# A change to a kernel

A Trainium2 kernel in raw Bass. Each change is traced through the code before it is run; then its result is given, and at the end why.

## The inputs

From the reference program:

~~~python
D_MODEL = 2048
BATCH = 1
SEQ = 256
DEPTH = 1
DEC_BATCH = 8
DEC_SEQ = 4
PAST_LEN = 2048
PAGE_SIZE = 128
CONV_WIDTH = D_MODEL // 2
CONV_K = 3
POOL_WIDTH = D_MODEL // 2
POOL_WINDOWS = (2, 4, 8, 16)
N_POOL_GROUPS = 4
POOL_GROUP = POOL_WIDTH // N_POOL_GROUPS
POOL_STATE = 15
CHUNK = 128
GMLP_WIDTH = D_MODEL // 2
GMLP_HEAD = 128
GMLP_HEADS = GMLP_WIDTH // GMLP_HEAD
N_BRANCH = 3
IN_COLS = 3 * CONV_WIDTH + POOL_WIDTH + 2 * GMLP_WIDTH + N_BRANCH * D_MODEL
N_GROUPS_MOE = 4
EXP_PER_GROUP = 4
N_EXPERTS = N_GROUPS_MOE * EXP_PER_GROUP
TOP_K = 2
D_FF_EXPERT = D_MODEL // 4
EPS = 1e-6
kernel_name = 'hybrid_conv_pool_gmlp_hmoe_step'
_drawn_inputs = setup_inputs
def setup_inputs(seed: int = 0) -> dict:
    key = jax.random.key(seed)
    ks = jax.random.split(key, 32)
    f32 = jnp.float32
    def nrm(k, shape, scale=1.0):
        return jax.random.normal(k, shape, f32) * scale
    D = D_MODEL
    return {
        'x_prompt': nrm(ks[0], (BATCH, SEQ, D)),
        'x_sample': nrm(ks[1], (DEC_BATCH, DEC_SEQ, D)),
        'c_prompt': nrm(ks[2], (BATCH, D)),
        'c_sample': nrm(ks[3], (DEC_BATCH, D)),
        'state_conv': nrm(ks[4], (DEPTH, DEC_BATCH, CONV_K - 1, CONV_WIDTH)),
        'state_pool': nrm(ks[5], (DEPTH, DEC_BATCH, POOL_STATE, POOL_WIDTH)),
        'w_ada': nrm(ks[6], (DEPTH, D, 6 * D), 0.2 * D ** -0.5),
        'b_ada': nrm(ks[7], (DEPTH, 6 * D), 0.01),
        'g_norm1': 1.0 + nrm(ks[8], (DEPTH, D), 0.05),
        'w_in': nrm(ks[9], (DEPTH, D, IN_COLS), D ** -0.5),
        'conv_w': nrm(ks[10], (DEPTH, CONV_K, CONV_WIDTH), CONV_K ** -0.5),
        'pool_w': nrm(ks[11], (DEPTH, N_POOL_GROUPS, POOL_GROUP, POOL_GROUP), POOL_GROUP ** -0.5),
        'pool_scale': 1.0 + nrm(ks[12], (DEPTH, POOL_WIDTH), 0.1),
        'g_v': 1.0 + nrm(ks[13], (DEPTH, GMLP_WIDTH), 0.05),
        'w_s': nrm(ks[14], (DEPTH, GMLP_HEADS, CHUNK, CHUNK), CHUNK ** -0.5),
        'b_s': 1.0 + nrm(ks[15], (DEPTH, GMLP_HEADS, CHUNK), 0.1),
        'w_br': nrm(ks[16], (DEPTH, N_BRANCH, CONV_WIDTH, D), CONV_WIDTH ** -0.5),
        'w_o': nrm(ks[17], (DEPTH, D, D), D ** -0.5),
        'g_norm2': 1.0 + nrm(ks[18], (DEPTH, D), 0.05),
        'w_rg': nrm(ks[19], (DEPTH, D, N_GROUPS_MOE), D ** -0.5),
        'b_rg': nrm(ks[20], (DEPTH, N_GROUPS_MOE), 0.01),
        'w_re': nrm(ks[21], (DEPTH, D, N_EXPERTS), D ** -0.5),
        'b_re': nrm(ks[22], (DEPTH, N_EXPERTS), 0.01),
        'w_gate': nrm(ks[23], (DEPTH, N_EXPERTS, D, D_FF_EXPERT), D ** -0.5),
        'w_up': nrm(ks[24], (DEPTH, N_EXPERTS, D, D_FF_EXPERT), D ** -0.5),
        'w_down': nrm(ks[25], (DEPTH, N_EXPERTS, D_FF_EXPERT, D), D_FF_EXPERT ** -0.5),
        'g_final': 1.0 + nrm(ks[26], (D,), 0.05),
    }
def setup_inputs(seed=0):
    import zlib
    import numpy as np
    out = dict(_drawn_inputs(seed))
    spreads = {}
    factors = {'b_ada': 2.971,
     'pool_scale': 4.403,
     'b_s': 4.389,
     'g_norm2': 4.323,
     'b_rg': 8.0,
     'b_re': 8.0}
    for name, (base, spread) in spreads.items():
        noise = np.random.default_rng([zlib.crc32(name.encode()), seed]).standard_normal(out[name].shape)
        drawn = base * np.exp(spread * noise) if base else spread * noise
        out[name] = __import__('jax').numpy.asarray(drawn.astype(out[name].dtype))
    for name, factor in factors.items():
        out[name] = (out[name] * factor).astype(out[name].dtype)
    return out
~~~

## The kernel

This version passes the check below. Parts that the changes do not touch are left out, as marked.

~~~python
from contextlib import ExitStack
import concourse.bass as bass
from concourse import mybir
from concourse.bass import ds
F32 = mybir.dt.float32
F32R = mybir.dt.float32r
I32 = mybir.dt.int32
ALU = mybir.AluOpType
ACT = mybir.ActivationFunctionType
AX_X = mybir.AxisListType.X
P = 128
D = 2048
KT = D // P
# ... lines 14 to 16 left out
T = TP + TS
# ... lines 18 to 20 left out
WT = W // P
NPAR = 4
PST = 15
HALF = 8
NSPL = 3
NE, EPG, NG = 16, 4, 4
NR = NG + NE
FF = D // 4
FT = FF // P
CAP = 64
# ... lines 31 to 36 stand in the diff
KB = 1024
SQ_BEFORE = 5
ADA1_BLOCKS = 8
ADA_CHUNKS = 4
# ... lines 41 to 56 left out
class Tally:
# ... lines 58 to 61 left out
    def loop_from(self, n, reg, per):
        self.at, self.reg, self.per, self.k = n, reg, per, 0
# ... lines 64 to 76 left out
def build(nc, x_in, c_in, conv_in, pool_in, par_in, inv_in, w_ada, w_mix, w_gt, w_br, w_o, pool_w, w_s, b_s,
          w_r, b_r, w_gate, w_up, w_down, y_out, conv_out, pool_out, v_out):
    ctx = ExitStack()
    with ctx:
# ... lines 81 to 96 left out
        BANK_OF = (5, 6, 7, 4, 0, 2, 3, 5, 6, 7, 4, 5)
# ... lines 98 to 107 left out
        dring = [at(f"dring{k}", 8 * KB * k, [P, D]) for k in range(12)]
# ... lines 109 to 129 left out
        x1, = region(o_y, o_p, ("x1", [P, KT, T], F32))
        h2, = region(o_y + 2 * KT * T * 4, o_p, ("h2", [P, KT, T], F32))
        thi, tlo = region(o_h, o_y, ("thi", [P, 2, D], F32R), ("tlo", [P, 2, D], F32R))
        sq4, = region(o_h, o_y, ("sq4", [P, KT, T], F32))
        o_x1 = o_y + KT * T * 4
        third, ylo, oh3, prompt_rows, sample_rows = region(
# ... lines 136 to 144 left out
        wr, mod, par, ident, ones, tri, iota, sel, sel2, w4, br, valid, lg, mk, cb, rk, sc, rnd, cbg, wS = region(
            o_p, o_end, *lasting)
        sg = at("sg", o_p, [P, FF])
        hidT = at("hidT", o_p, [P, FT, 2 * CAP])
# ... lines 149 to 152 left out
        sT = [sT0, sT1]
# ... lines 154 to 156 left out
        a1, a2, v_var, v_rs, v_t = region(
# ... lines 158 to 166 left out
        oh, yhi = region(o_q, o_end, ("oh", [P, 3, EPG * CAP], F32R), ("yhi", [P, D], F32R))
        early = [at("early0", o_x1 + size([P, D]), [P, 4, 512]), at("early1", o_q + size([P, 3, EPG * CAP]), [P, 4, 512])]
        bank_g = ctx.enter_context(nc.psum_tensor("bank_g", [P, 4, 512], F32))
        bank_y = ctx.enter_context(nc.psum_tensor("bank_y", [P, 4, 512], F32))
        bank = [bank_g[:, k, :] for k in range(4)] + [bank_y[:, k, :] for k in range(4)]
        R_VAR, R_STD, R_RS, R_TMP, R_MAX, R_EQ, R_FIRST, R_ONE = 0, 1, 2, 3, 4, 9, 29, 34
        R_LEFT, R_MAX2, R_FIRST2, R_ONE2, R_GRP, R_ARG, R_EXP, R_W1, R_W2, R_DEN = 54, 70, 74, 78, 94, 98, 106, 114, 118, 122
        def sem(name):
            return ctx.enter_context(nc.semaphore(name))
        x_loaded, c_loaded, par_loaded, mixpar_loaded, x1_loaded = (
            sem(n) for n in ("x_loaded", "c_loaded", "par_loaded", "mixpar_loaded", "x1_loaded"))
        slot_loaded = [sem(f"slot_loaded{k}") for k in range(12)]
# ... lines 179 to 192 left out
        sums_done, pool_mm, vtr_done, mix_mm = (sem(n) for n in ("sums_done", "pool_mm", "vtr_done", "mix_mm"))
        logit_sums, logits_done, htr_done, rank_done = (sem(n) for n in ("logit_sums", "logits_done", "htr_done", "rank_done"))
        gath_done, tr_done, st_done, scat_done, moe_used = (
            sem(n) for n in ("gath_done", "tr_done", "st_done", "scat_done", "moe_used"))
        sq_ready, std_ready, part_ready, hh_ready, hi_ready = (
            sem(n) for n in ("sq_ready", "std_ready", "part_ready", "hh_ready", "hi_ready"))
# ... lines 199 to 202 left out
        xg_a, gu_saved, sg_ready, st_ready, yhi_ready = (
            sem(n) for n in ("xg_a", "gu_saved", "sg_ready", "st_ready", "yhi_ready"))
        dch, var_ready, mod_ready, h_ready, hl_ready, lo_ready, rs_ready = (
            sem(n) for n in ("dch", "var_ready", "mod_ready", "h_ready", "hl_ready", "lo_ready", "rs_ready"))
        vn_ready, vtok_d, yc_ready, merged_ready, ml_ready, x1_ready, tlo_ready, sq15_ready = (
            sem(n) for n in ("vn_ready", "vtok_d", "yc_ready", "merged_ready", "ml_ready", "x1_ready", "tlo_ready", "sq15_ready"))
        exp_in, mk_ready, rounds_ready, oh_ready, gc_ready, xg_d, hid_ready, ylo_ready, acc_ready, round_ready, y_ready = (
            sem(n) for n in ("exp_in", "mk_ready", "rounds_ready", "oh_ready", "gc_ready", "xg_d", "hid_ready",
                             "ylo_ready", "acc_ready", "round_ready", "y_ready"))
        hidt_ready, ws_ready, pads_ready = sem("hidt_ready"), sem("ws_ready"), sem("pads_ready")
        sums4_ready, diag_ready, gf_ready, last_rs = (sem(n) for n in ("sums4_ready", "diag_ready", "gf_ready", "last_rs"))
# ... lines 214 to 217 left out
        pch, consts, masked, ya_ready, d_ready, ybs_ready, ycs_ready, sqs_ready, hs_ready, yp_ready = (
            sem(n) for n in ("pch", "consts", "masked", "ya_ready", "d_ready", "ybs_ready", "ycs_ready", "sqs_ready",
                             "hs_ready", "yp_ready"))
        def first_unit(u):
            h, t = u // FIRST, u % FIRST
            src = first_raw[:, u] if u < NSPL else mixw[t // 2][:, HALF * (t % 2):HALF * (t % 2 + 1), :]
# ... lines 224 to 252 left out
        def _(sp):
# ... lines 254 to 260 left out
            for k in range(8):
                sp.dma_start(ring8[k][:], ada_src(slice(4 * (k // 4), 4 * (k // 4) + 1), k % 4))\
                    .then_inc(slot_loaded[k], 16)
            def first_load(u):
                src, loaded, _, _, _ = first_unit(u)
# ... lines 266 to 270 left out
                sp.dma_start(src, w_mix[t, :, HALF * h:HALF * (h + 1), :]).then_inc(loaded, 16)
            for u in range(NSPL):
                first_load(u)
            for k in range(8):
                sp.wait_ge(ada_used, k + 1)
                blk = 1 + 4 * (k // 4)
                sp.dma_start(ring8[k][:], ada_src(slice(blk, blk + 1), k % 4)).then_inc(slot_loaded[k], 16)
            def ada_late(n, j):
# ... lines 279 to 281 left out
                elif j < 2:
                    sp.wait_ge(sums_done, 1)
# ... lines 284 to 322 left out
            def ada_load(i, a):
                sp.wait_ge(ada_used, i * SET_CHUNKS + (ADA1_USED + a - 1))
                j, h = a // 2, a % 2
                for b in range(2):
                    src = w_ada[ds(i * 2 + (ADA1_BLOCKS + b), 1), j:j + 1, :, 2 * h:2 * h + 2, :]
# ... lines 328 to 363 left out
            def pair_load(n, c, by=3):
                k = (c + by) % 12
                e = ds(n * 2 + c % 2, 1)
                if c < GU_CHUNKS:
                    sp.dma_start(ring8[k][:], gate_up(n, c)).then_inc(slot_loaded[k], 16)
# ... lines 369 to 374 stand in the diff
                pair_load(0, c)
            sp.wait_ge(merged_ready, KT + 1)
            sp.dma_start(x1[:], x_in).then_inc(x1_loaded, 16)
            sp.wait_ge(ml_ready, 4)
            for c in (3, 4):
                pair_load(0, c)
            for s in range(3):
                wo_load(1, s)
            pair_load(0, 5)
            sp.dma_start(early[0][:], gate_up(0, 12)).then_inc(early_loaded[0], 16)
            with sp.Fori(2, 5) as v:
# ... lines 386 to 388 left out
            for f in range(13, KT):
                sp.wait_ge(lo_ready, WO_BASE + 2 * f + 2)
                pair_load(0, 9 + f % 3)
            sp.wait_ge(w_used, ALL_HALVES + NSPL)
            for c in (6, 7, 8):
                pair_load(0, c)
            sp.wait_ge(mk_ready, 1)
            sp.dma_start(early[1][:], gate_up(0, 13)).then_inc(early_loaded[1], 16)
            for c in range(14, PAIR_CHUNKS):
                sp.wait_ge(moe_used, c + 1 - 14)
                pair_load(0, c, 1)
# ... lines 400 to 422 stand in the diff
            sp.wait_ge(v_stored, 16)
            for k in range(2):
                sp.wait_ge(pst_stored[k], 16 * WT // 2)
        @block.gpsimd
        def _(gp):
# ... lines 428 to 457 left out
            for f in range(WT):
# ... lines 459 to 476 left out
                gp.tensor_tensor(yl, bg, yh.bitcast(F32), ALU.subtract).then_inc(ya_ready, 1)
# ... lines 478 to 490 left out
                src, src_s, bufs = pp[:], ps_[:], [pa, pb_]
                for k in range(n):
# ... lines 493 to 498 left out
                    src, src_s = dst, dst_s
# ... lines 500 to 505 left out
                gp.tensor_tensor(p_s, mean_s[:, :, 16:20], ps_[:, :, 16:20], ALU.subtract).then_inc(d_ready, 1)
# ... lines 507 to 512 left out
            for f in range(WT):
# ... lines 514 to 517 left out
                gp.tensor_tensor(ysp[:, 4 * f + 2, :], proj[:, 4 * f + 2, :],
                                 ysp[:, 4 * f + 3, :].bitcast(F32), ALU.subtract).then_inc(ybs_ready, 1)
            gp.wait_ge(v_stored, 16)
            gp.wait_ge(vtr_done, 6)
            for f in range(WT):
# ... lines 523 to 525 left out
                gp.tensor_tensor(ysp[:, 5 * WT + f, :], proj[:, 5 * WT + f, :],
                                 ysp[:, 4 * WT + f, :].bitcast(F32), ALU.subtract).then_inc(ycs_ready, 1)
# ... lines 528 to 542 left out
            for f in range(KT):
                gp.wait_ge(x1_ready, 3 + f + 1)
                gp.tensor_tensor(h2[:, f, TP:T].rearrange("p (b l) -> p b l", l=NL), x1[:, f, TP:T].rearrange("p (b l) -> p b l", l=NL),
                                 a2[:, f, 1:NSEQ].unsqueeze(2).broadcast_to([P, NB, NL]), ALU.mult).then_inc(xa_sample, 1)
                if f < KT - 1:
                    chain.link(gp.tensor_tensor(sqt[:] if f else sqs[:], x1[:, f, :], x1[:, f, :], ALU.mult))
                    if f:
                        last = gp.tensor_tensor(sqs[:], sqs[:], sqt[:], ALU.add)
                        chain.link(last) if f < KT - 2 else last.then_inc(sqs_ready, 1)
            for q in range(BATCHES):
                gp.wait_ge(sq_ready, SQ_BEFORE + q + 1)
# ... lines 554 to 563 stand in the diff
            act.sem_inc(sig_ready, 3)
            for s in from_one["scalar"]:
                act.sem_inc(s, 1)
            def split_hi(unit):
                src, loaded, value, u, b = unit
                act.wait_ge(loaded, value)
                act.wait_ge(w_used, u + 1)
                act.activation(wh[:, b], src, ACT.Copy).then_inc(hi_ready, 1)
            def root(n):
                act.wait_ge(var_ready, n)
                act.activation(v_rs[:], v_var[:], ACT.Sqrt).then_inc(std_ready, 1)
            def save_part(n, used=None):
                act.wait_ge(ada_used, n * 4 + 4 if used is None else used)
                act.wait_ge(ada_sel, n + 1)
                act.activation(part[:], bank[6][:], ACT.Copy).then_inc(part_ready, 1)
# ... lines 579 to 585 left out
            for q in range(4):
                act.activation(sq1[:, 4 * q:4 * q + 4, :], xa[:, 4 * q:4 * q + 4, :], ACT.Square).then_inc(sq_ready, 1)
            root(1)
            def h_heads(q):
                modulate(xa, a1, SH1, q, q + 1)
                act.wait_ge(hp_ready, q + 1)
                act.activation(hh[:, 4 * q:4 * q + 4, :], xa[:, 4 * q:4 * q + 4, :], ACT.Copy).then_inc(hh_ready, 1)
            def first_of(u):
                return first_unit(u) if u < 2 * FIRST else mix_unit(FIRST_IT, u - 2 * FIRST)
            def save_first(t):
                act.wait_ge(w_used, t + 1 + NSPL)
                act.activation(partial[:, t, :], bank[t % MIX_RING][:, 0:T], ACT.Copy).then_inc(first_saved, 1)
# ... lines 598 to 624 left out
            def mix_step(it, s, unit):
                split_hi(unit(it, 2 * s + 3))
                act.wait_ge(w_used, it * 12 + (2 * s + 2 + NSPL))
                act.activation(proj[:, ds(it * MIX_RING + s, 1), :].rearrange("p a t -> p (a t)"),
                               bank[s][:, 0:T], ACT.Copy).then_inc(tile_saved, 1)
# ... lines 630 to 639 left out
            for s in range(MIX_RING):
                mix_step(MIX_IT - 1, s, mix_then_gates)
                if s == 0:
                    for f in range(WT):
                        act.wait_ge(pool_mm, f + 1)
                        act.activation(proj[:, 4 * f + 2, :], bank[6 + f % 2][:, 0:T], ACT.Copy,
                                       scale=par[:, C_PS + f:C_PS + f + 1]).then_inc(yb_ready, 1)
# ... lines 647 to 650 left out
                    act.activation(vsq[:], proj[:, 4 * WT:5 * WT, :], ACT.Square).then_inc(sq_ready, 1)
# ... lines 652 to 655 left out
            def merged_heads(q):
                act.wait_ge(merged_ready, 4 * q + 4 + 1)
                act.activation(mh[:, 4 * q:4 * q + 4, :], merged[:, 4 * q:4 * q + 4, :], ACT.Copy).then_inc(mh_ready, 1)
# ... lines 659 to 680 left out
            act.activation(v_rs[:, TP:T].rearrange("p (b l) -> p b l", l=NL),
                           bank[3][:, 1:NSEQ].unsqueeze(2).broadcast_to([P, NB, NL]), ACT.Copy).then_inc(shx_ready, 1)
            for f in range(KT):
# ... lines 684 to 687 left out
                act.activation(h2[:, f, 0:TP], x1[:, f, 0:TP], ACT.Copy, scale=a2[:, f, 0:1]).then_inc(xa_prompt, 1)
# ... lines 689 to 695 left out
            act.activation(lgp[:], bank[4][:, 0:T], ACT.Copy).then_inc(lgp_ready, 1)
            act.wait_ge(var_ready, 3)
            act.activation(rt[:, :, R_STD:R_STD + 1], rt[:, :, R_VAR:R_VAR + 1], ACT.Sqrt).then_inc(std_ready, 1)
            def take(u):
# ... lines 700 to 703 left out
                if t_ == 2:
                    last = act.activation(third[0:2 * TS, 512 * q:512 * q + 512], b[0:2 * TS, :], ACT.Copy, scale=r[0:2 * TS, :])
                else:
                    last = act.activation(thi[:, t_, 512 * q:512 * q + 512], b, ACT.Copy, scale=r)
                last.then_inc(thi_ready, 1)
# ... lines 709 to 715 stand in the diff
                    act.wait_ge(gath_done, i * 8 + (2 * q + 1) + 1)
                    act.activation(xg[:, 4 * q:4 * q + 2, :], bank[7 if first and q == 0 else 2].rearrange("p (a n) -> p a n", a=2), ACT.Copy)\
                        .then_inc(xg_a, 1)
                    if first and q == 0:
                        act.wait_ge(exp_in, 1)
                        act.activation(rt[:, :, R_EXP:R_EXP + 8], rt[:, :, R_ARG:R_ARG + 8], ACT.Exp).then_inc(exp_ready, 1)
                    if first and q == 1:
                        for u in (9, 10, 11):
                            take(u)
                for p in range(2):
                    m1 = i * 2 + (p + 1)
                    act.wait_ge(moe_used, m1 * PAIR_CHUNKS - (PAIR_CHUNKS - GU_CHUNKS))
                    act.activation(sg[:], bank[0][:], ACT.Silu).then_inc(sg_ready, 1)
                    act.wait_ge(st_done, m1 + 1)
# ... lines 730 to 754 stand in the diff
            dve.sem_inc(x1_ready, 3)
            dve.sem_inc(ylo_ready, 4)
            dve.sem_inc(acc_ready, BATCHES)
            for s in from_one["vector"]:
                dve.sem_inc(s, 1)
            def tt(out, a, b, op):
                return dve.tensor_tensor(out, a, b, op)
            def split_lo(unit):
                src, _, _, u, b = unit
                dve.wait_ge(hi_ready, u + 1)
                tt(wl[:, b], src, wh[:, b].bitcast(F32), ALU.subtract).then_inc(lo_ready, 1)
# ... lines 766 to 799 left out
            dve.wait_ge(sums_done, 1)
# ... lines 801 to 803 left out
            def h_quarter(q):
# ... lines 805 to 810 left out
                tt(hl[:, sl, :], xa[:, sl, :], hh[:, sl, :].bitcast(F32), ALU.subtract).then_inc(hl_ready, 1)
# ... lines 812 to 839 left out
            for s in range(MIX_RING):
                for k in (2 * s + 3, 2 * s + 4):
                    split_lo(mix_then_gates(MIX_IT - 1, k))
                if s == 1:
                    dve.wait_ge(sums_done, 2)
# ... lines 845 to 863 left out
            def merged_rests(q):
                dve.wait_ge(mh_ready, q + 1)
                sl = slice(4 * q, 4 * q + 4)
                tt(ml[:, sl, :], merged[:, sl, :], mh[:, sl, :].bitcast(F32), ALU.subtract).then_inc(ml_ready, 1)
# ... lines 868 to 909 left out
            for f in range(KT):
# ... lines 911 to 914 left out
                if f < 4:
                    dve.wait_ge(sh_hi, f + 1)
                    to = third[96:96 + NSEQ, 512 * f:512 * f + 512]
                    tt(to, bank[4 + f][96:96 + NSEQ, :], to.bitcast(F32), ALU.subtract).then_inc(sh_lo, 1)
                if f == 4:
                    dve.wait_ge(shl_done, 1)
                    tt(shl[:], bank[3][:, T:T + 96].rearrange("p (t e) -> p t e", e=32)[:, :, 0:NR],
                       br[:].unsqueeze(1).broadcast_to([P, 3, NR]), ALU.add).then_inc(shl_ready, 1)
            dve.wait_ge(x1_ready, 3 + KT)
            tt(lgp[:], x1[:, KT - 1, :], x1[:, KT - 1, :], ALU.mult).then_inc(sq15_ready, 1)
# ... lines 925 to 945 left out
            def rest(u):
# ... lines 947 to 951 left out
                dve.scalar_tensor_tensor(to, bank[BANK_OF[u]][rows, :], rt[rows, t_, R_RS:R_RS + 1], head.bitcast(F32),
                                         ALU.mult, ALU.subtract).then_inc(tlo_ready, 1)
# ... lines 954 to 967 left out
            tt(by4(mk[:]), by4(col(R_EQ, NE)), each4(col(R_GRP, NG), NG), ALU.mult).then_inc(mk_ready, 1)
            chain.link(tt(col(R_ARG, NG), lg[:, :, 0:NG], wide(col(R_MAX), NG), ALU.subtract))
            tt(col(R_ARG + NG, NG), col(R_MAX2, NG), col(R_MAX + 1, NG), ALU.subtract).then_inc(exp_in, 1)
# ... lines 971 to 979 left out
            def weigh(four):
                dve.tensor_copy(cbg[:], cb[:, :, four]).then_inc(cbg_ready, 1)
            def one_hot(four):
                tt(oh[:].rearrange("p t (e c) -> p t e c", e=EPG),
                   iota[:].unsqueeze(1).unsqueeze(1).broadcast_to([P, 3, EPG, CAP]),
                   rk[:, :, four].unsqueeze(3).broadcast_to([P, 3, EPG, CAP]), ALU.is_equal).then_inc(oh_ready, 1)
            one_hot(slice(0, EPG))
            dve.tensor_scalar(rk[:, :, NE:NE + EPG], rk[:, :, 0:EPG], -float(CAP), None, ALU.add)
            rest(2)
            rest(3)
            rest(4)
            def count_rounds():
                dve.tensor_scalar(sc[:, 0, 1:6], iota[:, 0:5], float(CAP), None, ALU.mult)
# ... lines 993 to 1000 stand in the diff
                chain.link(dve.tensor_scalar(col(R_W1, NG), col(R_EXP + NG, NG), 1.0, None, ALU.add))
                chain.link(tt(col(R_W1, NG), col(R_W1, NG), wide(col(R_DEN), NG), ALU.mult))
                chain.link(dve.reciprocal(col(R_W1, NG), col(R_W1, NG)))
                chain.link(tt(col(R_W2, NG), col(R_W1, NG), col(R_EXP + NG, NG), ALU.mult))
                chain.link(tt(best, best, each4(col(R_W1, NG), NG), ALU.mult))
                chain.link(tt(second, second, each4(col(R_W2, NG), NG), ALU.mult))
                chain.link(tt(best, best, second, ALU.add))
# ... lines 1008 to 1017 stand in the diff
                tt(four_seqs(scaled[:]), four_seqs(b[:, :, TP:T]),
                   mod[:, GT2 + 4 * q:GT2 + 4 * q + 4, 1:NSEQ].unsqueeze(3).broadcast_to([P, 4, NB, NL]), ALU.mult)\
                    .then_inc(dch, 1)
                for k in range(4):
                    f = 4 * q + k
                    dve.scalar_tensor_tensor(x1[:, f, 0:TP], b[:, k, 0:TP], mod[:, GT2 + f, 0:1], x1[:, f, 0:TP],
# ... lines 1024 to 1030 stand in the diff
                save_gather(0)
                if first:
                    for u in (5, 6):
                        rest(u)
                    count_rounds()
                    combine()
                    rest(7)
                    rest(8)
                for p in range(2):
                    m1 = i * 2 + (p + 1)
                    total = i * (2 * BATCHES) + p * BATCHES
                    idle = first and p == 0
                    for q in range(3):
                        if p == 0:
                            save_gather(q + 1)
                        if idle and q == 0:
# ... lines 1047 to 1053 stand in the diff
                    for h in range(2):
                        c = T + 2 * p + h
# ... lines 1056 to 1093 stand in the diff
            dve.tensor_scalar(lc(0), bank_g[:, 1, 0:3], 1.0 / (32 * D), EPS, ALU.mult, ALU.add).then_inc(var_ready, 1)
            dve.wait_ge(std_ready, 4)
            chain.link(dve.reciprocal(lc(6), lc(3)))
            chain.link(dve.scalar_tensor_tensor(lc(9), lc(6), -0.5, lc(6), ALU.mult, ALU.mult))
            chain.link(tt(lc(9), lc(9), lc(0), ALU.mult))
# ... lines 1099 to 1109 stand in the diff
            pe.sem_inc(scat_done, BATCHES)
            for s in from_one["tensor"]:
                pe.sem_inc(s, 1)
            mm = pe.matmul
            def sums(src, n, b, q_of):
                for f in range(n):
                    if f % q_of == 0:
                        sums.quarter += 1
                        pe.wait_ge(sq_ready, sums.quarter)
                    last = mm(bank[b][:, 0:T], ones[:], src[:, f, :], start=f == 0, stop=f == n - 1)
                last.then_inc(sums_done, 1)
# ... lines 1121 to 1234 left out
            for h in range(WT):
# ... lines 1236 to 1242 left out
                mm(b[:, TP:T], vtok[0:TS, 2, P * h:P * h + P], bd[:, h, :], start=True, stop=True).then_inc(mix_mm, 1)
# ... lines 1244 to 1246 left out
            def branch(ot, n):
                pe.wait_ge([ya_ready, ybs_ready, ycs_ready][n], [WT, 2 * WT, 2 * WT][n])
                first = ysp[:, 0:4 * WT, :].rearrange("p (f k) t -> p k f t", k=4)
# ... lines 1250 to 1277 left out
            def shifts():
                pe.wait_ge(merged_ready, KT + 1)
                for f in range(KT):
                    c = f % 4
                    last = mm(bank[3][32 * c:32 * c + 32, 0:NSEQ], wr[:, f, :], mod[:, SH2 + f, :], start=f < 4, stop=f >= KT - 4,
                              tile_position=(0, 32 * c))
# ... lines 1284 to 1296 left out
                                  start=True, stop=True, **({} if n == P else {"tile_position": (0, n * d)}))
                return last
            def logits(q):
                for c in range(4):
# ... lines 1301 to 1303 left out
                    mm(bank[4][32 * c:32 * c + 32, 0:T], wr[:, f, :], h2[:, f, :], start=q == 0, stop=q == 3 and c > 0,
                       tile_position=(0, 32 * c))
            for f in range(KT):
# ... lines 1307 to 1314 left out
                if f == 0:
                    pe.wait_ge(shx_ready, 1)
                    by_token(v_rs, T, NR, bank[3]).then_inc(shl_done, 1)
# ... lines 1318 to 1323 left out
            def turn(units):
                for u in units:
# ... lines 1326 to 1328 left out
                    before = [v for v in range(u) if BANK_OF[v] == BANK_OF[u]]
# ... lines 1330 to 1338 left out
                                      start=True, stop=True, **({} if n == P else {"tile_position": (0, TS * d)}))
# ... lines 1340 to 1343 left out
            mm(bank[4][0:32, 0:T], sumrow[:], sqs[:], start=False, stop=False, tile_position=(0, 0))
            pe.wait_ge(sq15_ready, 1)
            mm(bank[4][0:32, 0:T], sumrow[:], lgp[:], start=False, stop=True, tile_position=(0, 0)).then_inc(logit_sums, 1)
# ... lines 1347 to 1352 left out
            marks = mk[:].rearrange("p t e -> p (t e)")
            mm(bank[1][:, 0:3 * NE], tri[:], marks, start=True, stop=False)
            mm(bank[1][:, NE:3 * NE].rearrange("p (t e) -> p t e", e=NE), ones[:],
               mk[:, 0:1, :].broadcast_to([P, 2, NE]), start=False, stop=False)
# ... lines 1357 to 1368 stand in the diff
                    piece_read((2, 6, 7, 10)[q])
                if q:
                    pe.wait_ge(xg_a, i * 4 + q)
                    pe.wait_ge(xg_d, i * 4 + q)
                else:
                    pe.wait_ge(st_ready, i * 2 + 1)
                    pe.wait_ge(ws_ready, i * 2 + 1)
                def to(d):
                    return bank[((7, 4) if first and q == 0 else (2, 3))[d // 2]][:, 256 * (d % 2):256 * (d % 2) + 256], P * (4 * q + d)
                for d in range(4):
                    out, f0 = to(d)
                    if first and q == 0 and d == 2:
# ... lines 1381 to 1388 left out
                for d in range(4):
                    out, f0 = to(d)
# ... lines 1391 to 1393 left out
            def chunk_wait(m, c, by=3):
                k = (c + by) % 12
                pe.wait_ge(slot_loaded[k], m * 32 + (16 * (c // 12 + 1) + slot_uses(k)))
                return k
            def early_chunks():
                for h in range(2):
                    pe.wait_ge(early_loaded[h], 16)
                    pe.sem_inc(slot_loaded[1 + h], 16)
                return early
            def third_rows(i):
                pe.wait_ge(oh_ready, i + 1)
                pe.wait_ge(hid_ready, i * 2 + 1)
                for t_ in range(3):
# ... lines 1407 to 1413 stand in the diff
                    piece_read(4)
                for p in range(2):
                    m = i * 2 + p
                    total = i * (2 * BATCHES) + p * BATCHES
                    idle = first and p == 0
                    slots = [slice(CAP * (2 * p + h), CAP * (2 * p + h) + CAP) for h in range(2)]
                    pe.wait_ge(hid_ready, m + 1)
                    for c in range(4):
                        for b in range(2):
                            if idle and 4 * c + 2 * b == 12:
                                held = early_chunks()
                            else:
                                held = [ring8[chunk_wait(m, 4 * c + 2 * b + h, 1 if idle and c == 3 else 3)] for h in range(2)]
                            for k in range(4):
# ... lines 1428 to 1430 left out
                                done = [mm(bank[b][CAP * h:CAP * h + CAP, :], xg[:, kt, slots[h]], held[h][:, k, :],
                                           start=kt == 0, stop=kt == KT - 1, tile_position=(0, CAP * h)) for h in range(2)]
                            for last in done:
                                last.then_inc(moe_used, 1)
                        if idle and c == 1:
                            turn((9, 10, 11))
                        if p == 0 and c < 3:
                            gather(i, c + 1, first)
# ... lines 1439 to 1445 stand in the diff
                    pair = slice(2 * CAP * p, 2 * CAP * (p + 1))
                    for t_, (c0, n) in enumerate(TT):
                        mm(bank[3][:, c0:c0 + n], oh[:, t_, pair].bitcast(F32), ident[:, 0:n], start=True, stop=True)
                    for t_ in range(3):
# ... lines 1450 to 1462 stand in the diff
                            done = [mm(bank_y[CAP * h:CAP * h + CAP, b, :], hidT[:, c, CAP * h:CAP * h + CAP],
                                       held[h][:, 512 * b:512 * b + 512], start=c == 0, stop=c == FT - 1,
                                       tile_position=(0, CAP * h)) for h in range(2)]
                        for last in done:
# ... lines 1467 to 1480 stand in the diff
                    pe.wait_ge(sq_ready, SQ_BEFORE + f // 4 + 1)
                last = mm(bank_g[32 * c:32 * c + 32, 0, 0:T], ones[:, 0:32], sq4[:, f, :], start=f < 4, stop=f >= KT - 4,
                          tile_position=(0, 32 * c))
            last.then_inc(sums_done, 1)
            pe.wait_ge(sums4_ready, 1)
            for t_, (c0, n) in enumerate(TT):
                last = mm(bank_g[0:n, 1, t_:t_ + 1], sums4[:, c0:c0 + n], ones[:, 0:1], start=True, stop=True)
            last.then_inc(sums_done, 1)
            pe.wait_ge(diag_ready, 1)
            for t_, (c0, n) in enumerate(TT):
                last = mm(bank_g[:, 2, c0:c0 + n], ones[0:n, :], diag[0:n, t_, 0:n], start=True, stop=True)
            last.then_inc(sums_done, 1)
# ... lines 1493 to 1499 left out
     pool_scale, g_v, w_s, b_s, w_br, w_o, g_norm2, w_rg, b_rg, w_re, b_re, w_gate, w_up, w_down, g_final) = (
# ... lines 1501 to 1542 left out
~~~

## The check

Each version is built for the chip and then run in the instruction-level simulator with its race detector on. The run must end, and the outputs must be finite and agree with the reference within bounds. A version can fail by a data race, a semaphore race, a deadlock, NaN or inf, wrong values, a read of memory that it has not written, or a refusal by the build. The simulator fills memory that was never written with NaN and refuses most reads of bytes that still belong to an earlier tile. The race detector takes semaphore waits and drains, with what follows from them, as order. Queue order serves between TensorE's matmuls and transposes, except in the row-tile case below; on another engine it does not order a compute instruction's write after an earlier compute instruction's read, whatever the distance. It also counts as data races, when nothing orders them, two engines on one PSUM bank and 32-partition quadrant, reads included; two matmuls from different row tiles of one tiling mode into one bank and quadrant; and two Pool instructions in which different Q7 cores both read or both write the same 16 partitions, the cores being counted from each operand's start partition. A wait on an engine's compute instruction covers its earlier compute instructions. Most reads of SBUF or PSUM bytes last written under another tensor's name are refused, padding included.

## Change 1, to the kernel above

~~~diff
--- before.py
+++ after.py
@@ -31,6 +31,7 @@
 NPAIR = NE // 2
 PAIR_CHUNKS = 24
 GU_CHUNKS = 16
+ROUND_CHUNKS = NPAIR * PAIR_CHUNKS
 BATCHES = 4
 EPS = 1e-6
 BIG = 3.0e38
@@ -369,6 +370,16 @@
                 else:
                     src = w_down[e].rearrange("a (k p) n -> p (a k) n", p=P)
                     sp.dma_start(dring[k][:], src[:, (c - GU_CHUNKS) // 2, :]).then_inc(slot_loaded[k], 16)
+            def end_load(c):
+                k = (c + 3) % 12
+                j = (c - GU_CHUNKS) // 2
+                src = w_down[2 * (NPAIR - 1) + c % 2].rearrange("(k p) n -> p k n", p=P)
+                if j < 2:
+                    sp.dma_start(dring[k][:].rearrange("p (k n) -> p k n", k=2), src[:, 2 * j:2 * j + 2, 0:1024])\
+                        .then_inc(slot_loaded[k], 16)
+                else:
+                    sp.dma_start(dring[k][:].rearrange("p (k n) -> p k n", k=4), src[:, :, 512 * j:512 * j + 512])\
+                        .then_inc(slot_loaded[k], 16)
             sp.wait_ge(lo_ready, WO_BASE)
             sp.wait_ge(ada_used, 32 + 4 * KT)
             for c in range(3):
@@ -400,23 +411,29 @@
             for c in range(PAIR_CHUNKS):
                 sp.wait_ge(moe_used, PAIR_CHUNKS + c + 1 - (10 if c < 10 else 14 if c < 12 else 12))
                 pair_load(1, c)
-            with sp.Fori(2, NPAIR) as n:
+            with sp.Fori(2, NPAIR - 1) as n:
                 for c in range(PAIR_CHUNKS):
                     sp.wait_ge(moe_used, n * PAIR_CHUNKS + (c + 1 - 12))
                     pair_load(n, c)
             sp.wait_ge(rounds_ready, 1)
-            rounds = sp.value_load(rnd[0:1, 0:1], min_val=1, max_val=-(-T // CAP))
-            with sp.If(rounds > 1):
-                with sp.Fori(1, rounds) as r:
-                    with sp.Fori(0, NPAIR) as n:
+            again = sp.value_load(rnd[0:1, 2:3], min_val=0, max_val=-(-T // CAP) - 1)
+            with sp.If(again > 0):
+                with sp.Fori(0, again) as r:
+                    for c in range(PAIR_CHUNKS):
+                        sp.wait_ge(moe_used, r * ROUND_CHUNKS + ((NPAIR - 1) * PAIR_CHUNKS + c + 1 - 12))
+                        pair_load(NPAIR - 1, c)
+                    with sp.Fori(0, NPAIR - 1) as n:
                         for c in range(PAIR_CHUNKS):
-                            sp.wait_ge(moe_used, r * (PAIR_CHUNKS * NPAIR) + n * PAIR_CHUNKS + (c + 1 - 12))
+                            sp.wait_ge(moe_used, r * ROUND_CHUNKS + n * PAIR_CHUNKS + (ROUND_CHUNKS + c + 1 - 12))
                             pair_load(n, c)
+            for c in range(PAIR_CHUNKS):
+                sp.wait_ge(moe_used, again * ROUND_CHUNKS + ((NPAIR - 1) * PAIR_CHUNKS + c + 1 - 12))
+                if c < GU_CHUNKS:
+                    pair_load(NPAIR - 1, c)
+                else:
+                    end_load(c)
             for q in range(4):
-                if q < 3:
-                    sp.wait_ge(y_ready, q + 1)
-                else:
-                    sp.wait_ge(yp_ready, 1)
+                sp.wait_ge(y_ready, q + 1)
                 sp.dma_start(y_out[:, 4 * q:4 * q + 4, :], h2[:, 4 * q:4 * q + 4, :]).then_inc(stores, 16)
             sp.wait_ge(stores, 16 * 4)
             sp.wait_ge(conv_stored, 16)
@@ -554,10 +571,6 @@
                 for f in range(4 * q, 4 * q + 4):
                     last = gp.tensor_scalar(h2[:, f, :], x1[:, f, :], par[:, C_GF + f:C_GF + f + 1], 0.0, ALU.mult, ALU.add)
                 last.then_inc(gf_ready, 1)
-            gp.wait_ge(gf_ready, BATCHES)
-            gp.wait_ge(last_rs, 1)
-            gp.tensor_tensor(h2[:, 12:KT, :], h2[:, 12:KT, :], v_rs[:].unsqueeze(1).broadcast_to([P, 4, T]), ALU.mult)\
-                .then_inc(yp_ready, 1)
         @block.scalar
         def _(act):
             act.sem_inc(tile_saved, MIX_RING)
@@ -709,7 +722,12 @@
             act.wait_ge(rs_ready, 1)
             for u in range(9):
                 take(u)
-            def experts(i, first):
+            def save_block(b):
+                act.activation(yhi[:, 512 * b:512 * b + 512], bank_y[:, b, :], ACT.Copy, scale=wS[:, 0:1]).then_inc(yhi_ready, 1)
+            def squares(q, total):
+                act.wait_ge(acc_ready, total + (6 + q))
+                act.activation(sq4[:, 4 * q:4 * q + 4, :], x1[:, 4 * q:4 * q + 4, :], ACT.Square).then_inc(sq_ready, 1)
+            def experts(i, first, final=False):
                 act.wait_ge(oh3_done, i + 1)
                 act.activation(oh3[:], bank[1][:, 0:EPG * CAP], ACT.Copy).then_inc(oh3_ready, 1)
                 for q in range(4):
@@ -730,25 +748,34 @@
                     act.activation(sT[p][:], bank[3][:, 0:T], ACT.Copy).then_inc(st_ready, 1)
                     act.wait_ge(tr_done, m1 + 1)
                     act.activation(hidT[:], bank[2].rearrange("p (f c) -> p f c", f=FT), ACT.Copy).then_inc(hidt_ready, 1)
-                    act.wait_ge(moe_used, m1 * PAIR_CHUNKS)
                     act.wait_ge(ws_ready, m1 + 1)
-                    for b in range(4):
-                        act.activation(yhi[:, 512 * b:512 * b + 512], bank_y[:, b, :], ACT.Copy, scale=wS[:, 0:1])\
-                            .then_inc(yhi_ready, 1)
+                    if p == 1 and final:
+                        total = i * (2 * BATCHES) + BATCHES
+                        act.wait_ge(moe_used, m1 * PAIR_CHUNKS - 4)
+                        save_block(0)
+                        save_block(1)
+                        act.wait_ge(moe_used, m1 * PAIR_CHUNKS - 2)
+                        save_block(2)
+                        squares(0, total)
+                        squares(1, total)
+                        act.wait_ge(moe_used, m1 * PAIR_CHUNKS)
+                        save_block(3)
+                        squares(2, total)
+                        squares(3, total)
+                    else:
+                        act.wait_ge(moe_used, m1 * PAIR_CHUNKS)
+                        for b in range(4):
+                            save_block(b)
             experts(0, True)
             act.wait_ge(rounds_ready, 1)
-            groups = act.value_load(rnd[0:1, 1:2], min_val=NG, max_val=NG * -(-T // CAP))
-            with act.Fori(1, groups) as i:
+            last_group = act.value_load(rnd[0:1, 3:4], min_val=NG - 1, max_val=NG * -(-T // CAP) - 1)
+            with act.Fori(1, last_group) as i:
                 experts(i, False)
-            for q in range(BATCHES):
-                act.wait_ge(acc_ready, groups * (2 * BATCHES) + (q + 2))
-                act.activation(sq4[:, 4 * q:4 * q + 4, :], x1[:, 4 * q:4 * q + 4, :], ACT.Square).then_inc(sq_ready, 1)
+            experts(last_group, False, True)
             act.wait_ge(sums_done, 3)
             act.activation(sums4[:], bank_g[:, 0, 0:T], ACT.Copy).then_inc(sums4_ready, 1)
             act.wait_ge(var_ready, 4)
             act.activation(sc[:, 0, 3:6], sc[:, 0, 0:3], ACT.Sqrt).then_inc(std_ready, 1)
-            act.wait_ge(sums_done, 5)
-            act.activation(v_rs[:], bank_g[:, 2, 0:T], ACT.Copy).then_inc(last_rs, 1)
         @block.vector
         def _(dve):
             chain = Tally(dve, dch)
@@ -993,8 +1020,8 @@
                 chain.link(dve.tensor_reduce(sc[:, 0, 0:1], sc[:, 0, 8:8 + NE], AX_X, ALU.max))
                 chain.link(tt(sc[:, 0, 1:6], sc[:, 0, 0:1].broadcast_to([P, 5]), sc[:, 0, 1:6], ALU.is_gt))
                 chain.link(dve.tensor_reduce(sc[:, 0, 6:7], sc[:, 0, 1:6], AX_X, ALU.add))
-                dve.tensor_copy(rnd[:, 0:1], sc[:, 0, 6:7])
-                dve.tensor_scalar(rnd[:, 1:2], sc[:, 0, 6:7], float(NG), None, ALU.mult).then_inc(rounds_ready, 1)
+                dve.tensor_scalar(rnd[:, 2:3], sc[:, 0, 6:7], -1.0, None, ALU.add)
+                dve.tensor_scalar(rnd[:, 3:4], sc[:, 0, 6:7], float(NG), -1.0, ALU.mult, ALU.add).then_inc(rounds_ready, 1)
             def combine():
                 dve.wait_ge(exp_ready, 1)
                 reduce(col(R_DEN), col(R_EXP, NG), ALU.add)
@@ -1008,10 +1035,8 @@
                 chain.link(tt(by4(cb[:, :, 0:NE]), best, each4(col(R_GRP, NG), NG), ALU.mult))
                 chain.link(dve.tensor_copy(cb[:, :, NE:NE + EPG], cb[:, :, 0:EPG]))
                 weigh(slice(0, EPG))
-            def save_scat(q, total, b=bank_y):
+            def save_scat(q, total, b):
                 dve.wait_ge(scat_done, total + (q + 1))
-                if b is not bank_y:
-                    dve.wait_ge(acc_ready, total + (q + 1))
                 four = slice(4 * q, 4 * q + 4)
                 def four_seqs(ap):
                     return ap.rearrange("p f (b l) -> p f b l", l=NL)
@@ -1024,7 +1049,12 @@
                                              ALU.mult, ALU.add)
                 chain.after()
                 tt(x1[:, four, TP:T], x1[:, four, TP:T], scaled[:], ALU.add).then_inc(acc_ready, 1)
-            def experts(i, g, first):
+            def rest_out(b, total):
+                dve.wait_ge(yhi_ready, total + (b + 1))
+                dve.scalar_tensor_tensor(ylo[:, 512 * b:512 * b + 512], bank_y[:, b, :], wS[:, 0:1],
+                                         yhi[:, 512 * b:512 * b + 512].bitcast(F32), ALU.mult, ALU.subtract)\
+                    .then_inc(ylo_ready, 1)
+            def experts(i, g, first, final=False):
                 def save_gather(q):
                     dve.wait_ge(gath_done, i * 8 + (2 * q + 2) + 1)
                     dve.tensor_copy(xg[:, 4 * q + 2:4 * q + 4, :], bank[4 if first and q == 0 else 3].rearrange("p (a n) -> p a n", a=2)).then_inc(xg_d, 1)
@@ -1047,7 +1077,7 @@
                             for u in (9, 10, 11):
                                 rest(u)
                         if not idle:
-                            save_scat(q, total)
+                            save_scat(q, total, bank_y)
                     dve.wait_ge(sg_ready, m1)
                     tt(sg[:], sg[:], bank[1][:], ALU.mult).then_inc(hid_ready, 1)
                     dve.wait_ge(st_ready, m1 + 1)
@@ -1056,38 +1086,47 @@
                         last = dve.tensor_copy(wS[CAP * h:CAP * h + CAP, :], bank[3][CAP * h:CAP * h + CAP, c:c + 1])
                     last.then_inc(ws_ready, 1)
                     if not idle:
-                        save_scat(3, total)
-                    if p == 1:
+                        save_scat(3, total, bank_y)
+                    if p == 1 and not final:
                         dve.wait_ge(st_done, m1 + 1)
                         weigh(ds(g * EPG + EPG, EPG))
                         one_hot(ds(g * EPG + EPG, EPG))
-                    for b in range(4):
-                        dve.wait_ge(yhi_ready, i * 8 + (4 * p + b + 1))
-                        dve.scalar_tensor_tensor(ylo[:, 512 * b:512 * b + 512], bank_y[:, b, :], wS[:, 0:1],
-                                                 yhi[:, 512 * b:512 * b + 512].bitcast(F32), ALU.mult, ALU.subtract)\
-                            .then_inc(ylo_ready, 1)
+                    if p == 1 and final:
+                        rest_out(0, total)
+                        rest_out(1, total)
+                        save_scat(0, total + BATCHES, bank_g)
+                        save_scat(1, total + BATCHES, bank_g)
+                        rest_out(2, total)
+                        save_scat(2, total + BATCHES, bank_g)
+                        rest_out(3, total)
+                        save_scat(3, total + BATCHES, bank_g)
+                    else:
+                        for b in range(4):
+                            rest_out(b, total)
             def next_round(r):
                 dve.wait_ge(oh_ready, r * NG + (NG + 1))
                 dve.tensor_scalar(rk[:], rk[:], -float(CAP), None, ALU.add).then_inc(round_ready, 1)
                 dve.wait_ge(round_ready, r + 1)
             experts(0, 0, True)
-            links = chain.n
-            with dve.Fori(1, NG) as g:
-                chain.loop_from(links - 2 * BATCHES, g, 2 * BATCHES)
+            dve.wait_ge(rounds_ready, 1)
+            again = dve.value_load(rnd[0:1, 2:3], min_val=0, max_val=-(-T // CAP) - 1)
+            last_group = dve.value_load(rnd[0:1, 3:4], min_val=NG - 1, max_val=NG * -(-T // CAP) - 1)
+            links = chain.n - 2 * BATCHES
+            with dve.Fori(1, NG - 1) as g:
+                chain.loop_from(links, g, 2 * BATCHES)
                 experts(g, g, False)
-            next_round(0)
-            dve.wait_ge(rounds_ready, 1)
-            rounds = dve.value_load(rnd[0:1, 0:1], min_val=1, max_val=-(-T // CAP))
-            with dve.If(rounds > 1):
-                with dve.Fori(1, rounds) as r:
-                    with dve.Fori(0, NG) as g:
-                        i = r * NG + g
-                        chain.loop_from(links - 2 * BATCHES, i, 2 * BATCHES)
+            with dve.If(again > 0):
+                with dve.Fori(0, again) as r:
+                    i = r * NG + (NG - 1)
+                    chain.loop_from(links, i, 2 * BATCHES)
+                    experts(i, NG - 1, False)
+                    next_round(r)
+                    with dve.Fori(0, NG - 1) as g:
+                        i = r * NG + g + NG
+                        chain.loop_from(links, i, 2 * BATCHES)
                         experts(i, g, False)
-                    next_round(r)
-            chain.loop_from(links - 2 * BATCHES, rounds, BATCHES * NPAIR)
-            for q in range(BATCHES):
-                save_scat(q, rounds * (BATCHES * NPAIR), bank_y[:] if q % 2 else bank_g[:])
+            chain.loop_from(links, last_group, 2 * BATCHES)
+            experts(last_group, NG - 1, False, True)
             def lc(a):
                 return sc[:, 0, a:a + 3]
             dve.wait_ge(sums_done, 4)
@@ -1099,11 +1138,11 @@
             chain.link(dve.scalar_tensor_tensor(lc(6), lc(9), 1.5, lc(6), ALU.add, ALU.mult))
             tt(diag[:], ident[:].unsqueeze(1).broadcast_to([P, 3, P]), lc(6).unsqueeze(2).broadcast_to([P, 3, P]), ALU.mult)\
                 .then_inc(diag_ready, 1)
-            dve.wait_ge(last_rs, 1)
-            for q in range(3):
+            dve.wait_ge(sums_done, 5)
+            for q in range(BATCHES):
                 dve.wait_ge(gf_ready, q + 1)
                 four = slice(4 * q, 4 * q + 4)
-                tt(h2[:, four, :], h2[:, four, :], v_rs[:].unsqueeze(1).broadcast_to([P, 4, T]), ALU.mult).then_inc(y_ready, 1)
+                tt(h2[:, four, :], h2[:, four, :], bank_g[:, 2:3, 0:T].broadcast_to([P, 4, T]), ALU.mult).then_inc(y_ready, 1)
         @block.tensor
         def _(pe):
             pe.sem_inc(w_used, NSPL)
@@ -1357,12 +1396,12 @@
             mm(bank[1][:, 2 * NE:3 * NE], ones[:], mk[:, 1, :], start=False, stop=True)
             mm(bank[1][:, 64:64 + 3 * NE], ones[:], marks, start=True, stop=True).then_inc(rank_done, 1)
             turn((7, 8))
-            def scatter(q, before, freed, b=bank_y):
+            def scatter(q, p, freed, b):
                 pe.wait_ge(acc_ready, freed)
                 for k in range(4):
                     f0 = P * (4 * q + k)
-                    mm(b[:, k, 0:T], yhi[:, f0:f0 + P], sT[before][:], start=True, stop=False)
-                    last = mm(b[:, k, 0:T], ylo[:, f0:f0 + P], sT[before][:], start=False, stop=True)
+                    mm(b[:, k, 0:T], yhi[:, f0:f0 + P], sT[p][:], start=True, stop=False)
+                    last = mm(b[:, k, 0:T], ylo[:, f0:f0 + P], sT[p][:], start=False, stop=True)
                 last.then_inc(scat_done, 1)
             def gather(i, q, first):
                 if first:
@@ -1407,7 +1446,37 @@
                     last = mm(bank[1][:, 0:EPG * CAP], (prompt_rows if t_ < 2 else sample_rows)[:], oh[:, t_, :], start=t_ == 0,
                               stop=t_ == 2)
                 last.then_inc(oh3_done, 1)
-            def experts(i, first):
+            def end_blocks(m, total):
+                for c in range(FT):
+                    if c % 2 == 0:
+                        held = [dring[chunk_wait(m, GU_CHUNKS + c + h)] for h in range(2)]
+                    for b in range(2):
+                        n0 = 1024 * (c % 2) + 512 * b
+                        done = [mm(bank_y[CAP * h:CAP * h + CAP, b, :], hidT[:, c, CAP * h:CAP * h + CAP], held[h][:, n0:n0 + 512],
+                                   start=c == 0, stop=c == FT - 1, tile_position=(0, CAP * h)) for h in range(2)]
+                    if c % 2 == 1:
+                        for last in done:
+                            last.then_inc(moe_used, 1)
+                for b in range(2, 4):
+                    held = [dring[chunk_wait(m, GU_CHUNKS + 2 * b + h)] for h in range(2)]
+                    if b == 2:
+                        pe.wait_ge(st_ready, m + 2)
+                        pe.wait_ge(ylo_ready, total + 5)
+                        scatter(0, 1, total + 5, bank_g)
+                        pe.wait_ge(ylo_ready, total + 6)
+                        scatter(1, 1, total + 6, bank_g)
+                    else:
+                        pe.wait_ge(ylo_ready, total + 7)
+                        scatter(2, 1, total + 7, bank_g)
+                    for c in range(FT):
+                        done = [mm(bank_y[CAP * h:CAP * h + CAP, b, :], hidT[:, c, CAP * h:CAP * h + CAP],
+                                   held[h][:, 512 * c:512 * c + 512], start=c == 0, stop=c == FT - 1,
+                                   tile_position=(0, CAP * h)) for h in range(2)]
+                    for last in done:
+                        last.then_inc(moe_used, 1)
+                pe.wait_ge(ylo_ready, total + 8)
+                scatter(3, 1, total + 8, bank_g)
+            def experts(i, first, final=False):
                 third_rows(i)
                 gather(i, 0, first)
                 if first:
@@ -1439,7 +1508,7 @@
                         if c == 0:
                             pe.wait_ge(ylo_ready, m * 4 + 4)
                         if c < 3 and not idle:
-                            scatter(c, 1 - p, total + (c + 1))
+                            scatter(c, 1 - p, total + (c + 1), bank_y)
                     pe.wait_ge(st_ready, m + 1)
                     pe.wait_ge(ws_ready, m + 1)
                     pe.wait_ge(cbg_ready, i + 1)
@@ -1450,13 +1519,16 @@
                         last = mm(bank[3][:, T:T + EPG], oh[:, t_, pair].bitcast(F32), cbg[:, t_, :], start=t_ == 0, stop=t_ == 2)
                     last.then_inc(st_done, 1)
                     if not idle:
-                        scatter(3, 1 - p, total + 4)
+                        scatter(3, 1 - p, total + 4, bank_y)
                     pe.wait_ge(hid_ready, m + 2)
                     for f in range(FT):
                         last = mm(bank[2][:, P * f:P * f + P], sg[:, P * f:P * f + P], ident[:], start=True, stop=True)
                     last.then_inc(tr_done, 1)
                     pe.wait_ge(acc_ready, total + (BATCHES + 1))
                     pe.wait_ge(hidt_ready, m + 1)
+                    if p == 1 and final:
+                        end_blocks(m, total)
+                        continue
                     for c in range(FT):
                         held = [dring[chunk_wait(m, GU_CHUNKS + 2 * c + h, 1 if idle else 3)] for h in range(2)]
                         for b in range(4):
@@ -1467,14 +1539,11 @@
                             last.then_inc(moe_used, 1)
             experts(0, True)
             pe.wait_ge(rounds_ready, 1)
-            groups = pe.value_load(rnd[0:1, 1:2], min_val=NG, max_val=NG * -(-T // CAP))
-            with pe.Fori(1, groups) as i:
+            last_group = pe.value_load(rnd[0:1, 3:4], min_val=NG - 1, max_val=NG * -(-T // CAP) - 1)
+            with pe.Fori(1, last_group) as i:
                 experts(i, False)
-            total = groups * (2 * BATCHES)
-            for q in range(BATCHES):
-                pe.wait_ge(ylo_ready, groups * 8 + (4 if q else 1))
-                scatter(q, 1, total + max(1, q), bank_y if q % 2 else bank_g)
-            pe.wait_ge(acc_ready, total + BATCHES)
+            experts(last_group, False, True)
+            pe.wait_ge(acc_ready, last_group * (2 * BATCHES) + (3 * BATCHES))
             for f in range(KT):
                 c = f % 4
                 if c == 0:
~~~

### Trace

1. Hunks in order.
 - `ROUND_CHUNKS = 192`.
 - `end_load` on `dring`, counting on `slot_loaded`.
 - SP loads: loop over `again`, then the last pair apart. Stores wait on `y_ready` only.
 - Pool: final multiply and `yp_ready` removed.
 - ACT: `save_block` and `squares` inside a `final` branch (`bank_y`, `yhi`, `sq4`, `acc_ready`, `sq_ready`). Loop runs to `last_group`. `last_rs` copy removed.
 - DVE: `rnd` columns 2 and 3. `rest_out`. Final branch interleaves `rest_out` with `save_scat(q, total + BATCHES, bank_g)`. Loops re-cut. `y` multiply reads `bank_g[:, 2:3, 0:T]`.
 - PE: `end_blocks` (`bank_y`, `bank_g`, `moe_used`, `scat_done`). Final sums wait on `acc_ready` at `last_group * 8 + 12`.

2. End chunk contents. For j = 0, 1 a slot holds rows k = 2j, 2j+1 with columns 0:1024. PE with c even takes `GU_CHUNKS + c + h`, so c = 0 gives chunks 16, 17 (j = 0) and c = 2 gives 18, 19 (j = 1), at `n0 = 1024 * (c % 2) + 512 * b`. For j = 2, 3 the slot holds four k by columns 512j:512j+512, read by `512 * c` from chunks 20, 21 and 22, 23. Layout and totals agree, 2048 elements a slot.

3. SP slot reuse. The wait for chunk c is 12 below the chunk's own count: c = 16 needs base + 5, when chunk c − 12 = 4 is used. c = 23 needs base + 12, reached in gate/up work. Repeat loop: pair 7 of round r, then pair n of round r+1 at r·192 + n·24 + 192 + c − 11. With again = 0 the tail gives 168 + c − 11, pair 7 of round 0. The counts close.

4. `moe_used` in `end_blocks`. c = 1 adds 2, c = 3 adds 2, block 2 adds 2, block 3 adds 2, so 8 as before. ACT's waits at −4, −2 and 0 below m1·24 match blocks 0/1, block 2 and block 3.

5. Baseline of `acc_ready`. The DVE adds `BATCHES` = 4, and the left-out `from_one` list may add 1. The old ACT line waited `groups * 8 + (q + 2)` before squaring quarter q. With baseline 4 and only four adds after groups·8, q = 3 would need groups·8 + 5 and would hang, so the passing code starts at 5. At the start of (i, p) the count is total + 1, total = 8i + 4p. After the four ordinary `save_scat` calls it is total + 5, as `pe.wait_ge(acc_ready, total + (BATCHES + 1))` says.

6. Does the final interleave deadlock? Let total = 8·last_group + 4. `ylo_ready` starts 4 ahead, so `rest_out(0)` makes total + 5.
 - PE waits that, runs `scatter(0)` with `acc_ready` total + 5 (met), and `scat_done` becomes total + 5. The DVE's `save_scat(0)` waits total + 4 + 1 and takes `acc_ready` to total + 6.
 - `scatter(1)` waits total + 6. `save_scat(1)` gives total + 7. PE runs block 2, ACT saves it, `rest_out(2)` follows.
 - `scatter(2)` waits total + 7; `save_scat(2)` gives total + 8. Block 3, `save_block(3)`, `rest_out(3)`, then `scatter(3)` on total + 8; `save_scat(3)` gives total + 9.
 - ACT's `squares(0)` and `squares(1)` wait total + 6 and + 7, both met without block 3. No cycle.

7. Are banks 0 to 3 free at `scatter(0)`? `hid_ready` covers banks 0 and 1, `hidt_ready` covers bank 2, `st_ready, m + 2` covers the `sT` copy from bank 3. The DVE's `wS` reads of bank 3 precede `rest_out(0)`, covered by the `ylo_ready` wait. Closed. `bank_y` reads of blocks 0 and 1 end before the PE writes of blocks 2 and 3, which go to other banks anyway.

8. After `end_blocks`, is `bank_g` free for the sums? PE runs `pe.wait_ge(acc_ready, last_group * (2 * BATCHES) + (3 * BATCHES))`, which is total + 8. That is `save_scat(2)`, a value `scatter(3)` has already required. Then f = 0 waits only `sq_ready` 6 (`squares(0)`, done early) and writes `bank_g[0:32, 0, 0:T]` with `start=f < 4`. Meanwhile the DVE's `save_scat(3, total + BATCHES, bank_g)` reads `b[:, k, ...]` for k = 0..3, so bank 0 first included.

9. Does another wait order them? In f = 0..11 the waits are `sq_ready` 6, 7 and 8. `squares(2)` needs total + 8 only. The first wait implying `save_scat(3)` is f = 12, `sq_ready` 9 through `squares(3)` at total + 9. Twelve matmuls on bank 0 therefore have no order against the DVE reads, in all four quadrants (c = 0..3). In the old code the same number sufficed because q = 3 scattered into `bank_y` (`bank_y if q % 2`) and q = 2 was the last in `bank_g`. The Trainium skill's PSUM page says a TensorE write against a VectorE read on one bank and quadrant collides. `save_scat(3)` starts only when `scatter(3)` has finished, which is also when the sums may issue, so the two overlap.

10. Remaining places. `squares` write `sq4` over `thi`/`tlo`, whose gathers ended in p = 0, covered through `acc_ready`. The early Pool write of `h2` meets `third`, `ylo`, `oh3` and the row tables: 8192 + 8192 + 1024 + 512 + 512 = 18432 bytes, if those tables are 512 bytes each (their lines are left out), exactly KT·T·4, so `h2` would start after them. The DVE `y` multiply has one PSUM input, legal, after `sums_done` 5. The shape of `rnd` is left out, so whether columns 2 and 3 exist is not shown.

11. Weighing: counts, layouts and the new interleave hold, but moving quarter 3 into `bank_g` leaves the old threshold one short. The sums would write bank 0 while the DVE still reads quarter 3 from it. No wait on any schedule orders the pair. It is met in the final group on every run, and the detector should report it before wrong values matter. Forecast: a data race on PSUM.

Verdict before the run: it fails with a data race (chance of passing: 4 in 100).

### Result

The version failed with a data race.

~~~text
PsumBankConflict: PSUM bank conflict (core 0): DVE READ(bank_g) and the earlier PE WRITE(bank_g) both use PSUM bank 0, partitions 0-31, and nothing orders them: the earlier instruction is PE instruction #8647 and engine DVE is only synchronized with PE instructions through #8646.
Prior Instruction I-10003 :  PE Matmult wait:S[sq_ready]>=6 out=[dt.float32@bank_g_set:[[2048, 32], [1, 288]]] in=[dt.float32@sq4_117_set:[[4608, 128], [1, 288]], dt.float32@ones_128_set:[[128, 128], [1, 32]]] start_tensor_calc=True stop_tensor_calc=False tile_size=(128, 32) tile_position=(0, 0) 
Current Instruction I-4567 : DVE TensorTensor wait:S[scat_done]>=R[DVE_tmp_4564] out=[dt.float32@scaled_149_set:[[128, 128], [1, 128]]] in=[dt.float32@bank_g_set+256:[[2048, 128], [512, 4], [1, 32]], dt.float32@mod_125_set+829:[[864, 128], [9, 4], [1, 8], [0, 4]]] op=AluOpType.mult  update:S[dch]++1
~~~

## Trying a fix

Steps 8 and 9 found this: PE #8647, waiting `sq_ready` 6, is the first sum into bank 0; the DVE read is `save_scat(3)`, synchronized only through #8646. The repair needs one count more before the sums, total + 9, which `save_scat(3)` itself supplies.

~~~diff
--- before.py
+++ after.py
@@ -1544,5 +1544,5 @@
                 experts(i, False)
             experts(last_group, False, True)
-            pe.wait_ge(acc_ready, last_group * (2 * BATCHES) + (3 * BATCHES))
+            pe.wait_ge(acc_ready, last_group * (2 * BATCHES) + (3 * BATCHES + 1))
             for f in range(KT):
                 c = f % 4
~~~

The last `acc_ready` increment, at `last_group * 8 + 13`, now comes before every sum, so the quarter 3 reads of all four banks precede the writes. The count is reachable: the first pair's wait for 5 with no adds shows a baseline of at least 5, and `save_scat(3)` needs only `scatter(3)`, issued earlier. What remains is a fault hidden in the tail, such as the early `h2` writes over left-out layouts; this looks unlikely. Chance of passing: 88 in 100.

The patched version passed the check.

The pass confirms that the closing sums now come after the read of quarter 3 and that the raised count is reached; the patched version was not run on a chip. It is a cure. It gives up starting the sums of quarters 0 to 2 beside the last save, an overlap that bank 0 did not allow. The forecast's doubt about `h2` rested on left-out layouts. The printed code shows no other place to mend.

## Why change 1 failed

What decides is the rule on the Trainium skill's PSUM page that a TensorE write and a VectorE read must not meet in one bank and quadrant. Before the change, sending quarter 3 to `bank_y` protected these lines, so the last `bank_g` read was already counted. A chip can be harmed as well (not run): where the two accesses overlap, the collision mostly spoils the read, and the sums can overwrite bank 0 first.

The trace in hindsight. The trace's forecast was right, by the real cause; steps 8 and 9 decided it. Step 5 is false for one pair: "At the start of (i, p) the count is total + 1" fails for i = 0, p = 0, where total is 0 and the count is 5; the final group is unaffected. Step 9's "`squares(2)` needs total + 8 only" leaves out that `save_block(3)` comes before it on ACT, behind a wait on `moe_used`; that does not bring in `save_scat(3)`. Step 5 also inferred the unseen `from_one` entry from the passing wait, and step 10 rested on left-out table sizes. Step 10's doubt about `rnd` columns 2 and 3 is settled in the simulator, since the patched version ran to its end through the loads of them and passed.

To carry over. When a change moves the last piece of work into a PSUM bank that later matmuls reuse, recount the semaphore threshold guarding that reuse, because the old value may have covered only the earlier pieces in that bank.
